# A change to a kernel

A Trainium2 kernel in Tile. Each change is traced through the code before it is run; then its result is given, and at the end why.

## The inputs

From the reference program:

~~~python
D_MODEL = 1024
BATCH = 1
SEQ = 256
DEPTH = 2
GRID_W = 64
CTX_LEN = 256
EPS = 1e-6
DEEPNORM_ALPHA = (2 * DEPTH) ** 0.25
DEEPNORM_BETA = (8 * DEPTH) ** -0.25
RET_HEADS = 8
RET_DK = 64
RET_DV = 128
RET_CHUNK = 128
RET_W = RET_HEADS * RET_DV
ATT_HEADS = 16
ATT_KV_HEADS = 4
ATT_DH = 64
ATT_W = ATT_HEADS * ATT_DH
Q_BLOCK = 128
ROPE_THETA = 10000.0
CONV_CH = 1024
CONV_K = 31
N_EXPERTS = 64
TOP_K = 8
N_GROUPS = 8
TOPK_GROUPS = 4
D_EXPERT = 256
D_SHARED = 256
ROUTED_SCALE = 2.5
MOE_BLOCK = 128
N_BRANCHES = 3
SPLIT_SIZES = (RET_HEADS * RET_DK, RET_HEADS * RET_DK, RET_W, RET_W,
               ATT_W, ATT_KV_HEADS * ATT_DH, ATT_KV_HEADS * ATT_DH,
               2 * CONV_CH, N_BRANCHES * D_MODEL)
D_IN = sum(SPLIT_SIZES)
kernel_name = 'hybrid_dit_retention_gqa_conformer_moe'
~~~

The reference program's inputs, by name, type and shape:

~~~text
x: float32 [1, 256, 1024]
c: float32 [1, 1024]
ctx: float32 [1, 256, 1024]
c_ctx: float32 [1024]
w_ada: float32 [2, 1024, 6144]
b_ada: float32 [2, 6144]
w_in: float32 [2, 1024, 9728]
ret_decay_logit: float32 [2, 2, 8]
att_q_norm: float32 [2, 64]
att_k_norm: float32 [2, 64]
conv_dw: float32 [2, 31, 1024]
conv_db: float32 [2, 1024]
conv_ln_g: float32 [2, 1024]
conv_ln_b: float32 [2, 1024]
w_ret_o: float32 [2, 1024, 1024]
w_att_o: float32 [2, 1024, 1024]
w_conv_o: float32 [2, 1024, 1024]
w_out: float32 [2, 1024, 1024]
ln1_g: float32 [2, 1024]
ln1_b: float32 [2, 1024]
w_router: float32 [2, 1024, 64]
router_bias: float32 [2, 64]
w_exp_gate: float32 [2, 64, 1024, 256]
w_exp_up: float32 [2, 64, 1024, 256]
w_exp_down: float32 [2, 64, 256, 1024]
w_sh_gate: float32 [2, 1024, 256]
w_sh_up: float32 [2, 1024, 256]
w_sh_down: float32 [2, 256, 1024]
ln2_g: float32 [2, 1024]
ln2_b: float32 [2, 1024]
~~~

## The kernel

This version passes the check below. Parts that the changes do not touch are left out, as marked.

~~~python
import numpy as np
from contextlib import ExitStack, contextmanager
import concourse.bass as bass
import concourse.tile as tile
from concourse import mybir
from concourse.bass import ds
from concourse.hw_specs import get_activation_tables
F32 = mybir.dt.float32
FR = mybir.dt.float32r
BF = mybir.dt.bfloat16
I32 = mybir.dt.int32
AF = mybir.ActivationFunctionType
OP = mybir.AluOpType
AX = mybir.AxisListType
PSUM = bass.MemoryType.PSUM
DRAM = bass.MemoryType.DRAM
D = 1024
T = 256
L = 2
EPS = 1e-6
ALPHA = (2 * L) ** 0.25
NE = 64
BIG = 3.0e38
CONV_BACK, QUERY_BACK = 300, 350
SHARE = {"ret": (1, 1), "att": (2, 2)}
LN_EXP = list(get_activation_tables("")).index("natural_log_exp_and_others")
CAPS = {0: [240, 204, 168, 164, 160, 152, 148, 144, 140, 128, 124, 120, 120, 116, 112, 112, 108, 104, 100, 100, 92, 92, 88,
# ... lines 28 to 32 left out
def spread(caps):
    kind = [(c > 64) + (c > 128) for c in caps]
    return sorted(range(NE), key=lambda s: ((kind[:s].count(kind[s]) + 0.5) / kind.count(kind[s]), s))
def blocks(cap):
    return [cap] if cap <= 128 else [128, cap - 128]
_C = {}
# ... lines 39 to 44 left out
NCONST = _off
S_RQ, S_RK, S_RV, S_RG, S_AQ, S_AK, S_AV, S_CU, S_GT = 0, 2, 4, 8, 12, 16, 17, 18, 26
def body(ctx, tc, A, out, dbg=None):
    nc = tc.nc
    pe, act, dve, pool, sp = nc.tensor, nc.scalar, nc.vector, nc.gpsimd, nc.sync
    def mkpool(name, bufs, space=None):
        kw = {} if space is None else {"space": space}
        return ctx.enter_context(tc.tile_pool(name=name, bufs=bufs, **kw))
# ... lines 53 to 56 left out
    def dump(name, ap):
        if dbg is not None and name in dbg:
            sp.dma_start(dbg[name], ap)
    nchunk = [0]
    def hilo(hi, lo, src, eng=dve):
        act.activation(hi, src, AF.Copy)
        eng.tensor_tensor(lo, src, hi, op=OP.subtract)
# ... lines 64 to 66 left out
    def split_on_pool(every):
        share.append(share[0])
        share[0] = every
        yield
        share[0] = share.pop()
    @contextmanager
    def weight_pool(name, raw, parts, own=False):
        with tc.tile_pool(name=name, bufs=1, reuse_waits="tile") as p:
            WP.append(dict(pool=p, raw=raw, parts=parts, own=own))
            yield
            WP.pop()
    def buffer(kind):
        scopes = [w for w in WP if w["own"]] if kind == "raw" else []
        scopes = scopes or WP
        i = turns[kind] % sum(w[kind] for w in scopes)
        turns[kind] += 1
        for w in scopes:
            if i < w[kind]:
                return w["pool"], w[kind]
            i -= w[kind]
    def load(ap):
        p, n = buffer("raw")
        w = p.tile([128, 2048], F32, name="raw", tag="raw", bufs=n)
        sp.dma_start(w, ap)
        return w
    def piece(w, j, nk):
        p, n = buffer("parts")
        hi, lo = (p.tile([128, 1024], FR, name=z, tag=z, bufs=n) for z in ("whi", "wlo"))
        nchunk[0] += 1
        hilo(hi, lo, w[:, j * 1024:j * 1024 + 1024], pool if share[0] and nchunk[0] % share[0] == 0 else dve)
        return tuple(z.rearrange("p (k n) -> p k n", k=nk) for z in (hi, lo))
    def chunk(ap, nk):
        w = load(ap) if isinstance(ap, bass.AP) else ap
        return [piece(w, j, nk) for j in range(2)]
    def slab(ap):
        return chunk(ap, 4)
    def w_ada(l, j):
        return A["w_ada"][l * 24 + j]
    cv = consts.tile([128, 8, 2], F32, name="cv")
    sp.dma_start(cv, A["cond"].rearrange("p (k n) -> p k n", k=8))
    FIRST = (0, 4, 1, 5, 2, 6, 3, 7)
    ctx.enter_context(weight_pool("weights", 2, 3))
    start = ctx.enter_context(ExitStack())
    start.enter_context(weight_pool("w_start", 6, 0))
    first = [load(w_ada(0, j)) for j in FIRST[:2]]
    cst = consts.tile([128, NCONST], F32, name="cst")
    sp.dma_start(cst, A["consts"])
    bT_ada = consts.tile([128, L, 6, 8], F32, name="bT_ada")
    sp.dma_start(bT_ada.rearrange("p l m k -> p (l m k)"), A["b_ada"])
    first += [load(w_ada(0, j)) for j in FIRST[2:4]]
    rows = []
    for t in range(4):
        rows.append(wk.tile([128, D], F32, name="row", tag="row", bufs=4))
        sp.dma_start(rows[t], A["tokens"][t * 128:t * 128 + 128])
    first += [load(w_ada(0, j)) for j in FIRST[4:]]
    def C(n, p=128):
        o, w = _C[n]
        return cst[:p, o:o + w]
    ident = C("ident")
    mean_d = consts.tile([128, 128], F32, name="mean_d")
    dve.memset(mean_d, 1.0 / D)
    mean_e = consts.tile([128, 128], F32, name="mean_e")
    dve.memset(mean_e, 1.0 / 128)
    ones_b = consts.tile([128, 128], BF, name="ones_b")
    dve.memset(ones_b, 1.0)
    upper_b = consts.tile([128, 128], BF, name="upper_b")
    dve.tensor_scalar(upper_b, C("iota"), C("eid"), None, op0=OP.is_gt)
    eps = consts.tile([128, 1], F32, name="eps")
# ... lines 135 to 139 left out
    def banks(*which):
        mms.append(which)
        yield
        mms.pop()
    def bank(tag="mm", bufs=1):
        if tag == "mm":
            mm_turn[mms[-1]] = i = mm_turn.get(mms[-1], -1) + 1
            tag = f"mm{mms[-1][i % len(mms[-1])]}"
        return ps.tile([128, 512], F32, name=tag, tag=tag, bufs=bufs)
    def mm(o, a, b, start, stop):
        ops = []
        for x, y in zip(a, b):
            ops += [(x[0], y[0]), (x[0], y[1])]
            if len(x) == 2:
                ops.append((x[1], y[0]))
        for i, (l_, r_) in enumerate(ops):
            pe.matmul(o, l_, r_, start=start and i == 0, stop=stop and i == len(ops) - 1)
    def rsqrt_small(P, o, var, n):
        v, a = (P.tile(list(o.shape), F32, name=z, tag="rs_" + z, bufs=2) for z in ("v", "a"))
        dve.tensor_scalar(v, var, n, EPS, op0=OP.mult, op1=OP.add)
        dve.tensor_scalar(o.bitcast(I32), v.bitcast(I32), 1, None, op0=OP.logical_shift_right)
        dve.tensor_scalar(o.bitcast(I32), o.bitcast(I32), -1.0, 1597463007.0, op0=OP.mult, op1=OP.add)
        for _ in range(3):
            dve.tensor_tensor(a, o, o, op=OP.mult)
            dve.scalar_tensor_tensor(a, a, -0.5, v, op0=OP.mult, op1=OP.mult)
            dve.scalar_tensor_tensor(o, a, 1.5, o, op0=OP.add, op1=OP.mult)
    def ln_exp_set():
        tc.keep_in_program_order(act.add_instruction(mybir.InstLoadActFuncSet(
            name=nc.get_next_instruction_name(), engine=mybir.EngineType.Activation, act_func_set_id=LN_EXP, ins=[], outs=[])))
    def rsqrt(o, var, n):
        act.activation(o, var, AF.Ln, bias=eps[:o.shape[0]], scale=n)
        act.activation(o, o, AF.Exp, scale=-0.5)
    act.activation(cv, cv, AF.Silu)
    modrow = dr.tile([L, 6, 16, 128], F32, name="modrow")
    modT = consts.tile([128, L, 6, 8, 2], F32, name="modT")
    for m in (1, 4):
        dve.tensor_scalar(bT_ada[:, :, m], bT_ada[:, :, m], 1.0, None, op0=OP.add)
    lnT = consts.tile([128, L * 4, 8], F32, name="lnT")
    sp.dma_start(lnT, A["lnT"].rearrange("p (i k) -> p i k", k=8))
    hb = consts.tile([128, 16, 512], FR, name="hb")
    def ada(l, chunks, loaded=()):
        done, last = {}, []
        def modulation(j, r):
            m, k0 = j // 4, 2 * (j % 4)
            q = bank("aux", 2)
            for i in range(2):
                pe.transpose(q[:, 2 * i:2 * i + 2], r[:, i * 128:i * 128 + 128], ident[:2, :2])
            dve.tensor_tensor(modT[:, l, m, k0:k0 + 2], q[:, :4].rearrange("p (a b) -> p a b", a=2),
                              bT_ada[:, l, m, k0:k0 + 2, None].to_broadcast([128, 2, 2]), op=OP.add)
            done[m] = done.get(m, 0) + 1
            if m > 1 and done[m] == 4:
                q = bank("aux", 2)
                pe.transpose(q[:16, :128], modT[:, l, m].rearrange("p k w -> p (k w)"), ident)
                s = wk.tile([16, 128], F32, name="modr", tag="modr")
                act.activation(s, q[:16, :128], AF.Copy)
                act.dma_start(modrow[l, m], s)
        for i, j in enumerate(chunks):
            w = loaded[i] if i < len(loaded) else load(w_ada(l, j))
            p = bank()
            r = wk.tile([2, 256], F32, name="adarow", tag="adarow", bufs=4)
            for k in range(8):
                pe.matmul(p[:2, :256], cv[:, k], w[:, k * 256:k * 256 + 256], start=k == 0, stop=k == 7)
            act.activation(r, p[:2, :256], AF.Copy)
            for c in last:
                modulation(*c)
            last = [(j, r)]
        modulation(*last[0])
    def bcast(P, ap, name, bufs=1):
        t = P.tile([128, D], F32, name=name, tag=name, bufs=bufs)
        sp.dma_start(t, ap.to_broadcast([128, D]))
        return t
    def mod_b(P, l, m, who, bufs=1):
        t = P.tile([128, D], F32, name=f"mod{m}", tag=f"mod{m}", bufs=bufs)
        ap = modrow[l:l + 1, m].rearrange("o (k w) c -> o w k c", w=2)[:, who]
        sp.dma_start(t.rearrange("p (k c) -> p k c", c=128), ap.to_broadcast([128, 8, 128]))
        return t
    lg = consts.tile([128, L * 16], F32, name="lg")
    sp.dma_start(lg, A["decay"].to_broadcast([128, L * 16]))
    e_, s_, s2, t_ = (consts.tile([128, L * 16], F32, name=n) for n in ("e_", "s_", "s2", "t_"))
# ... lines 219 to 231 left out
    lgx = consts.tile([128, 3, L * 8], F32, name="lgx")
# ... lines 233 to 237 left out
    h2d = dr.tile([512, D], F32, name="h2d")
    yd = dr.tile([512 + 128, D], F32, name="yd")
    gd = dr.tile([2, 8, 128, 512], F32, name="gd")
    xd = dr.tile([512, D], F32, name="xd")
    x1d = dr.tile([512, D], F32, name="x1d")
    def actt(name):
        return wk.tile([128, 512], F32, name=name, tag="act", bufs=3)
    def pool_of(name, side=None):
        return tc.tile_pool(name=name, bufs=1, reuse_waits="tile", side=side)
    def after_norm(l, m, ln):
        f = wk.tile([128, 2, 8, 2], F32, name="fuse", tag="fuse", bufs=1)
        g, b = (lnT[:, ln + i, :, None].to_broadcast([128, 8, 2]) for i in range(2))
        dve.tensor_tensor(f[:, 0], modT[:, l, m + 1], g, op=OP.mult)
        dve.tensor_tensor(f[:, 1], modT[:, l, m + 1], b, op=OP.mult)
        dve.tensor_tensor(f[:, 1], f[:, 1], modT[:, l, m], op=OP.add)
        return f[:, 0], f[:, 1]
    def enter(x, w, mod, hi, lo, halves=(0, 1)):
        for c in halves:
            p = bank("tr", 2)
            h_ = actt("h_")
            for k in range(4):
                ks = slice(k * 128, k * 128 + 128)
                pe.transpose(p[:, ks], x[:, c * 512 + k * 128:c * 512 + k * 128 + 128], ident)
            for k in range(4):
                ks = slice(k * 128, k * 128 + 128)
                f, b = (z[:, 4 * c + k, w:w + 1] for z in mod)
                act.activation(h_[:, ks], p[:, ks], AF.Identity, bias=b, scale=f)
            hilo(hi[:, 4 * c:4 * c + 4], lo[:, 4 * c:4 * c + 4], h_.rearrange("p (k n) -> p k n", k=4))
    def enter_mix(x, t, mod, halves=(0, 1)):
        ts = slice(t * 128, t * 128 + 128)
        enter(x, t // 2, mod, hb[:, 0:8, ts], hb[:, 8:16, ts], halves)
    def row(name):
        return wk.tile([128, D], F32, name=name, tag="row", bufs=4)
    h4 = lambda z: z.rearrange("p a (h e) -> p a h e", e=64)
    def rope(P, o, src):
        nh = src.shape[2]
        c_ = cosT[:, :, None, :].to_broadcast([128, 2, nh, 32])
        s__ = sinT[:, :, None, :].to_broadcast([128, 2, nh, 32])
        x1, x2 = src[:, :, :, 0:32], src[:, :, :, 32:64]
        for o_, y1, y2, op in ((o[:, :, :, 0:32], c_, s__, OP.subtract), (o[:, :, :, 32:64], s__, c_, OP.add)):
            tmp = P.tile([128, 2, nh, 32], F32, name="rtmp", tag="rtmp", bufs=2)
            dve.tensor_tensor(o_, x1, y1, op=OP.mult)
            dve.tensor_tensor(tmp, x2, y2, op=OP.mult)
            dve.tensor_tensor(o_, o_, tmp, op=op)
    ready = {}
    def mix(l):
        hT = [(hb[:, k], hb[:, 8 + k]) for k in range(8)]
        NQ = 512 if l == 0 else T
        NT = NQ // 128
        NS = NQ // T
        def wi(s):
            return ready.pop((l, s), None) or slab(A["w_in"][l * 38 + s])
        def wo(i, s):
            return slab(A["w_o"][(l * 4 + i) * 4 + s])
        def projT(w, n):
            o = [bank(), bank()]
            for h in range(2):
                for c in range(2):
                    mm(o[c][:, :n], [tuple(z[:, k, c * 128:c * 128 + 128] for z in w[h]) for k in range(4)],
                       [tuple(z[:, :n] for z in hT[4 * h + k]) for k in range(4)], h == 0, h == 1)
            return o
        def proj(w, src, nt):
            o = [bank().rearrange("p (a b) -> p a b", a=2) for _ in range(nt // 2)]
            for t in range(nt):
                for h in range(2):
                    mm(o[t // 2][:, t % 2], [tuple(z[:, t * 128:t * 128 + 128] for z in src[4 * h + k]) for k in range(4)],
                       [tuple(z[:, k] for z in w[h]) for k in range(4)], h == 0, h == 1)
            return o
        merged, early = [], set()
        with pool_of(f"mix{l}") as M:
            def newT():
                return [tuple(M.tile([128, NQ], FR, name="bT", tag="bT", bufs=16) for _ in range(2)) for _ in range(8)]
            def gates(br, s, ahead=False):
                gate = projT(wi(S_GT + br * 4 + s), NQ)
                sg = []
                for i in range(2):
                    sg.append(actt("sg")[:, :NQ])
                    act.activation(sg[i], gate[i][:, :NQ], AF.Copy if ahead else AF.Sigmoid)
                    if ahead:
                        act.dma_start(gd[br, 2 * s + i, :, :NQ], sg[i])
                        early.add((br, s))
                return sg
            def merge(br, bT, between=None):
                for s in range(4):
                    if between and s == 3:
                        between()
                    if (br, s) in early:
                        sg = []
                        for i in range(2):
                            sg.append(actt("sg")[:, :NQ])
                            act.dma_start(sg[i], gd[br, 2 * s + i, :, :NQ])
                            act.activation(sg[i], sg[i], AF.Sigmoid)
                    else:
                        sg = gates(br, s)
                    w = wo(br, s)
                    b = [bank(), bank()]
                    for h in range(2):
                        for c in range(2):
                            mm(b[c][:, :NQ], [tuple(z[:, k, c * 128:c * 128 + 128] for z in w[h]) for k in range(4)],
                               [bT[4 * h + k] for k in range(4)], h == 0, h == 1)
                    for i in range(2):
                        if len(merged) < 8:
                            if i == 0:
                                mg = row("mg")
                            m = mg[:, i * NQ:i * NQ + NQ]
                            dve.tensor_tensor(m, b[i][:, :NQ], sg[i], op=OP.mult)
                            merged.append(m)
                        else:
                            m = merged[2 * s + i]
                            dve.tensor_tensor(sg[i], b[i][:, :NQ], sg[i], op=OP.mult)
                            (dve if br == 1 and s == 3 else pool).tensor_tensor(m, m, sg[i], op=OP.add)
            with pool_of(f"conv{l}") as PC:
                conv_tile, conv_norm, conv_out = conv(l, PC, NQ, NS, lambda t: projT(wi(S_CU + t), NQ), newT)
                with pool_of(f"ret{l}") as P, split_on_pool(SHARE["ret"][l]):
                    bT = newT()
                    for p in retention(l, P, NQ, NS, NT, lambda s, nt: proj(wi(s), hT, nt),
                                       lambda s: projT(wi(s), NQ), bT):
                        conv_tile(2 * p)
                        conv_tile(2 * p + 1)
                    merge(0, bT, conv_norm)
                merge(2, conv_out(newT()))
            with pool_of(f"att{l}") as P, split_on_pool(SHARE["att"][l]):
                bT = newT()
                for p in attention(l, P, NQ, NS, NT, lambda s, nt: proj(wi(s), hT, nt), bT):
                    ada(l, range(8 + 4 * p, 12 + 4 * p))
                    if l == 0:
                        ada(1, FIRST[2 * p:2 * p + 2])
                    gates(1, p, True)
                merge(1, bT)
        return merged
    def stats(x_):
        st = wk.tile([128, 2, 6], F32, name="bst", tag="bst")
        mv = wk.tile([128, 2], F32, name="mv", tag="mv")
        for i in range(2):
            dve.bn_stats(st[:, i], x_[:, i * 512:i * 512 + 512])
        dve.bn_aggr(mv, st)
        return mv
    def root(mv):
        y = wk.tile([128, 1], F32, name="ny", tag="ny")
        rsqrt(y, mv[:, 1:2], 1.0)
        return y
    def normalise(x_, mv, y):
        dve.tensor_scalar(x_, x_, mv[:, 0:1], y, op0=OP.subtract, op1=OP.mult)
    def norm(x_):
        mv = stats(x_)
        v, y, a = (wk.tile([128, 1], F32, name=z, tag=z) for z in ("nv", "ny", "na"))
        dve.tensor_scalar(v, mv[:, 1:2], EPS, None, op0=OP.add)
        dve.tensor_scalar(y.bitcast(I32), v.bitcast(I32), 1, None, op0=OP.logical_shift_right)
        dve.tensor_scalar(y.bitcast(I32), y.bitcast(I32), -1.0, 1597463007.0, op0=OP.mult, op1=OP.add)
        for three in (3.0, 12.0, 768.0):
            dve.scalar_tensor_tensor(a, y, y, v, op0=OP.mult, op1=OP.mult)
            dve.scalar_tensor_tensor(y, a, -three, y, op0=OP.add, op1=OP.mult)
        dve.tensor_scalar(y, y, -1.0 / 8192, None, op0=OP.mult)
        normalise(x_, mv, y)
    def conv(l, P, NQ, NS, proj_t, newT):
        cpk = P.tile([128, 8, 34], F32, name="cpk")
        sp.dma_start(cpk, A["conv"][l].rearrange("p (t n) -> p t n", t=8))
        v = lambda z: z.rearrange("p (s n) -> p s n", s=NS)
        ys = []
        def conv_tile(t):
            pa, pg = proj_t(t)
            sg = actt("sg")[:, :NQ]
            act.activation(sg, pg[:, :NQ], AF.Sigmoid)
            G = P.tile([128, NS, T + 30], F32, name="G", tag="G", bufs=2)
            pool.memset(G[:, :, 0:15], 0.0)
            pool.memset(G[:, :, T + 15:], 0.0)
            dve.tensor_tensor(G[:, :, 15:T + 15], v(pa[:, :NQ]), v(sg), op=OP.mult)
            y = P.tile([128, NQ], F32, name="cy", tag="cy", bufs=8)
            dve.tensor_scalar(v(y), G[:, :, 0:T], cpk[:, t, 0:1], cpk[:, t, 31:32], op0=OP.mult, op1=OP.add)
            with tc.high_priority(offset=-CONV_BACK):
                for j in range(1, 31):
                    dve.scalar_tensor_tensor(v(y), G[:, :, j:j + T], cpk[:, t, j:j + 1], v(y), op0=OP.mult, op1=OP.add)
            ys.append(y)
        def conv_norm():
            def mean_of(zs):
                p = bank("aux", 2)
                pe.matmul(p[:, :NQ], mean_d, zs, start=True, stop=True)
                return p[:, :NQ]
            total, rs = (P.tile([128, NQ], F32, name=n) for n in ("csum", "crs"))
            pool.tensor_tensor(total, ys[0], ys[1], op=OP.add)
            for y in ys[2:]:
                pool.tensor_tensor(total, total, y, op=OP.add)
            mean = mean_of(total)
            for t in range(8):
                dve.tensor_tensor(ys[t], ys[t], mean, op=OP.subtract)
                sq = rs if t == 0 else actt("sq")[:, :NQ]
                act.activation(sq, ys[t], AF.Square)
                if t:
                    dve.tensor_tensor(rs, rs, sq, op=OP.add)
            ln_exp_set()
            rsqrt(rs, mean_of(rs), 1.0)
            for t in range(8):
                dve.tensor_tensor(ys[t], ys[t], rs, op=OP.mult)
                act.activation(ys[t], ys[t], AF.Silu, bias=cpk[:, t, 33:34], scale=cpk[:, t, 32:33])
        def conv_out(bT):
            for t in range(8):
                hilo(bT[t][0], bT[t][1], ys[t])
            return bT
        return conv_tile, conv_norm, conv_out
    def retention(l, P, NQ, NS, NT, proj_r, proj_t, bT):
        delta = C("delta").rearrange("p (j i) -> p j i", j=2)
        def two(name, dt=F32):
            return P.tile([128, 2, T], dt, name=name, tag=name, bufs=2)
# ... lines 441 to 457 left out
        for half in range(2):
            qT, kT = [], []
            for s0, nt, dst in ((S_RQ, NT, qT), (S_RK, 4, kT)):
# ... lines 461 to 465 left out
                for pr in range(2):
# ... lines 467 to 469 left out
                    hi = P.tile([128, nt * 128], FR, name="rqk", tag=f"rqk{s0}", bufs=4)
                    lo = P.tile([128, nt * 128], FR, name="rqk", tag=f"rqk{s0}", bufs=4)
                    hilo(hi[:, :nt * 128], lo[:, :nt * 128], p[:, :nt * 128])
                    dst.append((hi, lo))
            for pr in range(2):
                vb = proj_r(S_RV + half * 2 + pr, 4)
                vh, vl = (wk.tile([128, 4, 256], FR, name=n, tag="row", bufs=4) for n in ("vh", "vl"))
                for i in range(2):
                    h = lambda z: z.rearrange("p a (h e) -> p a h e", h=2)
                    vs, vc = P.tile([128, 2, 2], F32, name="vs", tag="vs", bufs=2), actt("vc").rearrange("p (a b) -> p a b", a=2)
# ... lines 480 to 485 left out
                for hh in range(2):
                    rgs.append(P.tile([128, NQ], F32, name="rg", tag="rg", bufs=2))
                    act.activation(rgs[hh], gt[hh][:, :NQ], AF.Silu)
                ln_exp_set()
                for hh in range(2):
# ... lines 491 to 496 left out
                    for w in range(NS):
                        qs = slice(w * T, w * T + T)
                        pairs = [(0, ml), (1, mx)] if w == 0 else [(1, ml)]
                        for ip, (kp, mk) in enumerate(pairs):
                            s_p = bank("tr", 2)
                            for j in range(2):
                                js = slice(kp * T + j * 128, kp * T + j * 128 + 128)
                                mm(s_p[:, j * T:j * T + T], [tuple(z[o:o + 64, js] for z in kT[pr])],
                                   [tuple(z[o:o + 64, qs] for z in qT[pr])], True, True)
                            a, ah, al = actt("sa").rearrange("p (j i) -> p j i", j=2), two("sah", FR), two("sal", FR)
                            dve.scalar_tensor_tensor(a, s_p.rearrange("p (j i) -> p j i", j=2), 0.125, mk,
# ... lines 508 to 512 left out
                    y = P.tile([128, NQ], F32, name="ry", tag="ry", bufs=2)
                    sq = actt("sq")[:, :NQ]
                    act.activation(sq, yp[:, :NQ], AF.Square)
                    vp = bank("aux", 2)
                    pe.matmul(vp[:, :NQ], mean_e, sq, start=True, stop=True)
                    rs = actt("rs")[:, :NQ]
                    rsqrt(rs, vp[:, :NQ], 1.0)
# ... lines 520 to 523 left out
    def attention(l, P, NQ, NS, NT, proj_r, bT):
        nrm = P.tile([128, 2, 64], F32, name="nrm")
        sp.dma_start(nrm.rearrange("p a e -> p (a e)"), A["qk_norm"][l:l + 1].to_broadcast([128, 128]))
        dve.tensor_scalar(nrm[:, 0], nrm[:, 0], 0.125, None, op0=OP.mult)
        def heads(s, nt, which):
            bs = [h4(b) for b in proj_r(s, nt)]
            nb = len(bs)
            z = P.tile([128, 4, 256], F32, name="z", tag="z", bufs=2)
            zn = P.tile([128, 512], F32, name="P", tag="P", bufs=4).rearrange("p (a n) -> p a n", a=2)
            ss, rr = (P.tile([128, 2, 2, 4], F32, name=n, tag=n, bufs=2) for n in ("ss", "rr"))
# ... lines 534 to 544 left out
        def turned(z, pr, nt, n, tag, bufs):
            p = bank("tr", 2)
            for t in range(nt):
                pe.transpose(p[:, t * 128:t * 128 + 128], z[:, t, pr * 128:pr * 128 + 128], ident)
            hi = P.tile([128, n], FR, name=tag, tag=tag, bufs=bufs)
            lo = P.tile([128, n], FR, name=tag, tag=tag, bufs=bufs)
            hilo(hi, lo, p[:, :n])
            return hi, lo
# ... lines 553 to 555 left out
        vh = P.tile([128, 4, 256], FR, name="avh")
        vl = P.tile([128, 4, 256], FR, name="avl")
        for i in range(2):
            hilo(vh[:, 2 * i:2 * i + 2], vl[:, 2 * i:2 * i + 2], vb[i])
        def queries(s):
            z = heads(S_AQ + s, NT, 0)
            return [turned(z, pr, NT, NQ, "aqT", 8) for pr in range(2)]
        qT = {0: queries(0)}
        for s in range(4):
            g = s // 2
            for pr in range(2):
# ... lines 567 to 573 left out
                for w in range(NS):
# ... lines 575 to 578 left out
                    for hh in range(2):
                        o = 64 * hh
                        pth = P.tile([128, 4, T], FR, name="pth", tag="pth", bufs=2)
                        ptl = P.tile([128, 4, T], FR, name="ptl", tag="ptl", bufs=2)
                        for qt in range(2):
                            qs = slice(w * T + qt * 128, w * T + qt * 128 + 128)
                            s_p = bank("aux", 2)[:, :nk * 128]
                            mm(s_p, [(qh[o:o + 64, qs], ql[o:o + 64, qs])],
                               [tuple(z_[o:o + 64, k0 * 128:512] for z_ in kT[g])], True, True)
                            st = P.tile([128, 2], F32, name="st", tag="st", bufs=4)
                            dve.tensor_reduce(st[:, 0:1], s_p, axis=AX.X, op=OP.max, negate=True)
                            pr_ = P.tile([128, 512], F32, name="P", tag="P", bufs=4)[:, :nk * 128]
                            act.activation(pr_, s_p, AF.Exp, bias=st[:, 0:1], accum_out=st[:, 1:2])
# ... lines 592 to 599 left out
                        mm(ob[:, hh], [(vh[:, k0 + k, vs], vl[:, k0 + k, vs]) for k in range(nk)],
                           [(pth[:, k], ptl[:, k]) for k in range(nk)], True, True)
                    for hh in range(2):
                        o = 64 * hh
                        qs = slice(w * T, w * T + T)
                        hilo(dst[0][o:o + 64, qs], dst[1][o:o + 64, qs], ob[o:o + 64, hh])
    def moe(l, merged, x_src):
        NT = 4 if l == 0 else 2
        NQ = NT * 128
        NS = NT // 2
        caps = CAPS[l]
        seq = spread(caps)
        with pool_of(f"moe{l}") as K, ExitStack() as es:
            def keep(name, shape, dt=F32):
                return K.tile(shape, dt, name=name)
# ... lines 615 to 619 left out
            rowp = [[K.tile([128, D], FR, name=f"row{z}{t}") for z in range(2)] for t in range(NT)] if gather else []
            routing = es.enter_context(ExitStack())
            Y = routing.enter_context(pool_of(f"rows{l}"))
            routing.enter_context(weight_pool(f"w_out{l}", 0, 5 - l))
            R = routing.enter_context(pool_of(f"route{l}"))
            def rt(name, shape, dt=F32):
                return R.tile(shape, dt, name=name)
# ... lines 627 to 640 left out
            def choose(t):
# ... lines 642 to 645 left out
                lg2 = R.tile([128, 64], F32, name="lg2", tag="lg2", bufs=2)
# ... lines 647 to 650 left out
                top, gs, gt, gm, et, gsum = (R.tile([128, n], F32, name=z, tag=z, bufs=2) for z, n in (
# ... lines 652 to 676 left out
            def weights(src, j):
                return chunk(src[:, j * 2048:j * 2048 + 2048], 2)
            def halves_gu(w, h, o, xh):
                for i in range(2):
                    mm(o, [xh(4 * h + 2 * i + k) for k in range(2)], [tuple(z[:, k] for z in w[i]) for k in range(2)],
                       h == 0 and i == 0, h == 1 and i == 1)
            def swiglu(o, b, n):
                sg = K.tile([128, 256], F32, name="sgl", tag="sgl", bufs=2)
                act.activation(sg[:n], b[:n, 0:256], AF.Silu)
                dve.tensor_tensor(o[:n], b[:n, 256:512], sg[:n], op=OP.mult)
            def hidden_T(hid, n):
                p = bank("tr", 2)
                for f in range(2):
                    pe.transpose(p[:, f * n:f * n + n], hid[:n, f * 128:f * 128 + 128], ident[:n, :n])
                return p[:, :2 * n].rearrange("p (f n) -> p f n", f=2)
            def hid_tiles():
                return [K.tile([128, 2, 128], FR, name="hid2", tag="hid2", bufs=4) for _ in range(2)]
            def dense(src, hx, use):
                w, sh = [weights(src, j) for j in range(2)], {}
                def up(t):
                    o = bank()
                    for h in range(2):
                        halves_gu(w[h], h, o, lambda k: hx(t, k))
                    hid = K.tile([128, 256], F32, name="hid", tag="hid", bufs=2)
                    swiglu(hid, o, 128)
                    sh[t] = hid_tiles()
                    hilo(*sh[t], hidden_T(hid, 128))
                def down(t):
                    if len(w) < 3:
                        w.append(weights(src, 2))
                    for c in range(2):
                        o = bank()
                        mm(o, [tuple(z[:, f] for z in sh[t]) for f in range(2)],
                           [tuple(z[:, f] for z in w[2][c]) for f in range(2)], True, True)
                        use(t, c, o)
                return up, down
            gb, bb = bcast(Y, A["ln"][l, 0:1], "lng"), bcast(Y, A["ln"][l, 1:2], "lnb")
            rowm = {}
            def by_rows(t):
                if t % 2 == 0:
                    rowm.update({m: mod_b(Y, l, m, t // 2) for m in (4, 3)})
                dve.tensor_tensor(xr[t], xr[t], gb, op=OP.mult)
                pool.tensor_tensor(xr[t], xr[t], bb, op=OP.add)
                act.dma_start(x1d[t * 128:t * 128 + 128], xr[t])
                h_ = Y.tile([128, D], F32, name="h2")
                dve.tensor_tensor(h_, xr[t], rowm[4], op=OP.mult)
                pool.tensor_tensor(h_, h_, rowm[3], op=OP.add)
                act.dma_start(h2d[t * 128:t * 128 + 128], h_)
                if gather:
                    hilo(*rowp[t], h_)
            ysh = {}
            def put(t, c, o):
                if c == 0:
                    ysh[t] = row("ysh")
                act.activation(ysh[t][:, c * 512:c * 512 + 512], o, AF.Copy)
                if c == 1:
                    act.dma_start(yd[t * 128:t * 128 + 128], ysh[t])
            def shared(*tiles):
                if not steps:
                    with split_on_pool(1):
                        steps.extend(dense(A["w_shared"][l], lambda t, k: tuple(z[:, k] for z in h2T[t]), put))
                for t in tiles:
                    steps[0](t)
                    with split_on_pool(1):
                        steps[1](t)
# ... lines 742 to 781 left out
            ep = bank("aux", 2)
            pe.matmul(ep[0:1, 0:64], C("eid", 64), perm, start=True, stop=True)
            dve.tensor_copy(eid, ep[0:1, 0:64])
            pp = bank("aux", 2)
# ... lines 786 to 795 left out
            for src, dst in ((gateT, gts), (posT, pos)):
                q = bank("aux", 2)
                for t in range(NT):
                    pe.matmul(q[:, t * 64:t * 64 + 64], src[:, t * 128:t * 128 + 128], perm, start=True, stop=True)
                act.activation(dst, tiles(q), AF.Copy)
            pool.tensor_copy(vals[:, :, :, 0], C("tok")[:, :NT, None].to_broadcast([128, NT, 64]))
# ... lines 802 to 806 left out
            op_ = bank("aux", 2)
            pe.matmul(op_[:, 0:1], mean_e, ov, start=True, stop=True)
            dve.tensor_scalar(ovi, op_[:, 0:1], 128.0, None, op0=OP.mult)
            dve.tensor_tensor(over, over, gts, op=OP.mult)
            def blk(s):
                return blocks(caps[seq[s]])
            GN = 8
# ... lines 814 to 830 left out
            def one_hot(s, to=None):
                ohs[s] = []
                for b, n in enumerate(blk(s)):
                    if to is None:
                        oh = K.tile([128, NT, 128], F32, name="oh", tag="oh", bufs=2)[:, :, :n]
                    else:
                        n = times(n) * 64
                        oh = to[:, :, first_slot[s, b]:first_slot[s, b] + n]
                    dve.scalar_tensor_tensor(oh, C("iota")[:, None, :n].to_broadcast([128, NT, n]), b * 128.0,
                                             pos[:, :, seq[s]:seq[s] + 1].to_broadcast([128, NT, n]),
                                             op0=OP.add, op1=OP.is_equal)
                    ohs[s].append(oh if to is None else oh.bitcast(F32))
            def new_tables():
                pend.append(bank("aux", 2))
                dve.memset(pend[0][:, :3 * (GN + 1)], 0.0)
            def table(s, flush=False):
# ... lines 847 to 856 left out
                tab = K.tile([128, GN + 1, 3], F32, name="tab", tag="tab", bufs=6)
                act.activation(tab[:, :m], pend[0][:, :3 * m].rearrange("p (s c) -> p s c", c=3), AF.Copy)
                ix = K.tile([128, GN + 1, 2], I32, name="ix", tag="ix", bufs=6)
                fx = K.tile([128, GN + 1], F32, name="fx", tag="fx", bufs=2)
# ... lines 861 to 867 left out
            def one_hots(j):
                if j < len(batches):
                    ohb[j] = K.tile([128, NT, 256], FR, name="ohb", tag="ohb", bufs=2)
                    new_tables()
                    for s in batches[j]:
                        one_hot(s, ohb[j])
            def tables(j):
                if j < len(batches):
                    for s in batches[j]:
                        table(s, s == batches[j][-1])
# ... lines 878 to 892 left out
            n_raw = 6 if gather else 7
            es.enter_context(weight_pool(f"w_moe{l}", n_raw, 0, True))
            if gather:
                WP[0]["own"] = True
                n_raw += WP[0]["raw"]
            turns["raw"] = 0
# ... lines 899 to 906 left out
            def ahead(n_raw, n_parts):
                while len(raws) < min(n_raw, len(order)):
                    s, j = order[len(raws)]
                    if s not in regs:
                        regs[s] = sp.value_load(eid[0:1, seq[s]:seq[s] + 1], min_val=0, max_val=63)
                    src = A["w_exp"][ds(regs[s] + l * 64, 1)].rearrange("o p n -> p (o n)")
                    raws.append(load(src[:, j * 2048:j * 2048 + 2048]))
                while len(parts) < min(n_parts, 256):
                    q = len(parts)
                    c = index[q // 4, q % 4 // 2]
                    ahead(c + 1, 0)
                    parts.append(piece(raws[c], q % 2, 2))
            LP, LR = 3, 6
# ... lines 920 to 923 left out
            if not gather:
                for i in range(2):
                    w = WP[0]["pool"].tile([128, 2048], F32, name="raw", tag="raw", bufs=WP[0]["raw"])
                    xgs += [w[:, :D], w[:, D:]]
                E = es.enter_context(pool_of(f"slots{l}"))
                for i in range(2):
                    xgs.append(E.tile([128, D], F32, name=f"xg{i}"))
            turn, nslot = [0], [0]
            def fetch(ix, rows_):
                xg = xgs[turn[0] % len(xgs)]
                turn[0] += 1
                pool.indirect_dma_start(out=xg[:rows_], out_offset=None, in_=h2d[:],
                                        in_offset=bass.IndirectOffsetOnAxis(ap=ix[:rows_, 0:1], axis=0))
                return xg
            def slot():
                nslot[0] += 1
                return hb[:, nslot[0] % 16].rearrange("p (k n) -> p k n", k=4)
# ... lines 941 to 974 left out
            def picked(j, s):
                def block(b, n):
                    f = 2 * first_slot[s, b]
                    if n <= 64:
                        return lambda k: (hb[:, 8 * (j % 2) + k, f:f + 128],)
                    return lambda k: tuple(hb[:, 8 * (j % 2) + k, f + z:f + z + n] for z in (0, 128))
                return [block(b, n) for b, n in enumerate(blk(s))]
            def take(s, i):
                q = 4 * s + i
                ahead(index[s, i // 2] + LR, q + LP + 1)
                return parts[q]
            def start(s):
                if s >= 64:
                    return
                xhs[s] = [fetch(tabs[s][b][1], n) for b, n in enumerate(blk(s))]
            def finish_in(s):
                if s < 64:
                    xhs[s] = [turned(xg, n) for xg, n in zip(xhs[s], blk(s))]
            def gate_up(s, i):
                if s >= 64:
                    return
                if i == 0:
                    os_[s] = [bank() for _ in blk(s)]
                w = take(s, i)
                for b, n in enumerate(blk(s)):
                    xh = xhs[s][b]
                    mm(os_[s][b][:128 if n <= 64 else n], [xh(2 * i + k) for k in range(2)],
                       [tuple(z[:, k] for z in w) for k in range(2)], i == 0, i == 3)
            def activate(s):
# ... lines 1004 to 1006 left out
                for b, n in enumerate(blk(s)):
                    o = os_[s][b]
                    hid = E.tile([128, 256], F32, name="hidp", tag="hidp", bufs=3)
# ... lines 1010 to 1017 left out
            def turn_hidden(s):
                if s < 0:
                    return
                shs[s] = []
                for hid, n in zip(hids[s], blk(s)):
                    n = max(n, 64)
                    hT_ = E.tile([128, 2, 128], F32, name="hT_", tag="hT_", bufs=4)
                    act.activation(hT_[:, :, :n], hidden_T(hid, n), AF.Copy)
                    shs[s].append(hT_)
# ... lines 1027 to 1043 left out
            def general():
# ... lines 1045 to 1059 left out
                with tc.For_i(0, 64, 1) as s:
                    e = sp.value_load(eid[0:1, ds(s, 1)], min_val=0, max_val=63)
                    gcol = K.tile([128, 4], F32, name="gcol", tag="gcol", bufs=2)
                    dve.tensor_copy(gcol[:, :NT], over[:, :, ds(s, 1)].rearrange("p t o -> p (t o)"))
                    def add(t, c, o):
                        cs = slice(c * 512, c * 512 + 512)
                        dve.scalar_tensor_tensor(acc[t][:, cs], o, gcol[:, t:t + 1], acc[t][:, cs],
                                                 op0=OP.mult, op1=OP.add)
# ... lines 1068 to 1082 left out
            with tc.If(flag > 0):
                with weight_pool(f"x_moe{l}", 1, 0, True):
                    general()
            turns["raw"] = 0
            E = es.enter_context(pool_of(f"hidden{l}"))
# ... lines 1088 to 1116 left out
                    gate_up(s, 2)
                    gate_up(s, 3)
                    activate(s)
                    if not gather and n + 1 < 64:
                        one_hot(n + 1)
                    if gather and s < 64 and i == 0:
                        one_hots(j + 2)
                    down(s - 1)
            es.close()
            WP[0]["own"] = False
            with pool_of(f"post{l}") as P:
                fs = [P.tile([128, D], F32, name=f"f{t}") for t in range(NT)]
                gb, bb = (P.tile([128, D], F32, name=n) for n in ("lng", "lnb"))
                xs = [P.tile([128, D], F32, name=f"x{t}") for t in range(NT)]
                if l + 1 < L:
                    mod = after_norm(l + 1, 0, 4 * l + 2)
                def add(t, eng):
                    eng.tensor_tensor(fs[t], fs[t], g5[t // 2], op=OP.mult)
                    dve.scalar_tensor_tensor(xs[t], xs[t], ALPHA, fs[t], op0=OP.mult, op1=OP.add)
                def leave(t, eng):
                    dve.tensor_tensor(xs[t], xs[t], gb, op=OP.mult)
                    eng.tensor_tensor(xs[t], xs[t], bb, op=OP.add)
                    act.dma_start((xd if l + 1 < L else out)[t * 128:t * 128 + 128], xs[t])
                with tc.manual_schedule():
                    if l + 1 < L:
                        w = load(A["w_in"][(l + 1) * 38 + S_RQ])
                    for t in range(NT):
                        sp.dma_start(xs[t], x1d[t * 128:t * 128 + 128])
                    g5 = [mod_b(P, l, 5, w_, NS) for w_ in range(NS)]
                    for t in range(NT):
                        sp.dma_start(fs[t], yd[t * 128:t * 128 + 128])
                    for i, z in ((2, gb), (3, bb)):
                        sp.dma_start(z, A["ln"][l, i:i + 1].to_broadcast([128, D]))
                    ln_exp_set()
                    if l + 1 < L:
                        ready[l + 1, S_RQ] = [piece(w, j, 4) for j in range(2)]
                    add(0, dve)
                    mv = [stats(xs[0])]
                    ys_ = [root(mv[0])]
                    add(1, pool)
                    if l + 1 < L:
                        normalise(xs[0], mv[0], ys_[0])
                        mv.append(stats(xs[1]))
                        enter_mix(xs[0], 0, mod, (0,))
                        ys_.append(root(mv[1]))
                        enter_mix(xs[0], 0, mod, (1,))
                        normalise(xs[1], mv[1], ys_[1])
                        enter_mix(xs[1], 1, mod)
                    else:
                        mv.append(stats(xs[1]))
                        ys_.append(root(mv[1]))
                        normalise(xs[0], mv[0], ys_[0])
                        leave(0, pool)
                        normalise(xs[1], mv[1], ys_[1])
                        leave(1, dve)
                for t in range(2, NT):
                    add(t, pool if t % 2 else dve)
                    m_ = stats(xs[t])
                    normalise(xs[t], m_, root(m_))
                    enter_mix(xs[t], t, mod)
                if l + 1 < L:
                    with tc.high_priority(offset=-100):
                        for t in range(NT):
                            leave(t, pool)
    xT = start.enter_context(pool_of("tokens")).tile([128, 8, 512], F32, name="xT")
    for t in range(4):
        for c in range(2):
            p = bank("tr", 2)
            for k in range(4):
                pe.transpose(p[:, k * 128:k * 128 + 128], rows[t][:, (4 * c + k) * 128:(4 * c + k) * 128 + 128], ident)
            dve.tensor_copy(xT[:, 4 * c:4 * c + 4, t * 128:t * 128 + 128], p.rearrange("p (k n) -> p k n", k=4))
    ada(0, FIRST, first)
    for k in range(8):
        h_ = actt("h_")
        for w in range(2):
            ws = slice(w * T, w * T + T)
            f, b = (modT[:, 0, m, k, w:w + 1] for m in (1, 0))
            act.activation(hb[:, k, ws], xT[:, k, ws], AF.Identity, bias=b, scale=f)
            dve.tensor_scalar(h_[:, ws], xT[:, k, ws], f, b, op0=OP.mult, op1=OP.add)
        dve.tensor_tensor(hb[:, 8 + k], h_, hb[:, k], op=OP.subtract)
    with pool_of("start") as P:
        z = P.tile([128, D], F32, name="z0")
        pool.memset(z, 0.0)
        act.dma_start(yd[512:640], z)
    start.close()
    for l in range(L):
        with weight_pool(f"w_mix{l}", l, l):
            merged = mix(l)
        moe(l, merged, A["tokens"] if l == 0 else xd)
def constants():
    c = np.zeros((128, NCONST), np.float32)
    def put(n, v):
        o, w = _C[n]
        c[:, o:o + w] = v
    p = np.arange(128)
    put("ident", np.eye(128))
    put("iota", np.arange(128)[None])
    put("tok", np.arange(4)[None] * 128 + p[:, None])
    put("eid", p[:, None])
    put("caps0", np.array(CAPS[0])[None])
    put("caps1", np.array(CAPS[1])[None])
    f32 = np.float32
    inv = (f32(10000.0) ** (-np.arange(16, dtype=f32) / f32(16))).astype(f32)
    t = np.arange(T)
    r_, c_ = (t // 64).astype(f32), (t % 64).astype(f32)
    ang = np.concatenate([r_[:, None] * inv, c_[:, None] * inv], 1).astype(f32)
    put("cos", np.cos(ang).reshape(2, 128, 32).transpose(1, 0, 2).reshape(128, 64))
    put("sin", np.sin(ang).reshape(2, 128, 32).transpose(1, 0, 2).reshape(128, 64))
    j = (np.arange(2)[None, :, None] * 128 + p[:, None, None])
    i = np.arange(256)[None, None, :]
    put("delta", (i - j).reshape(128, 512))
    put("dummy", 512 + p[:, None])
    return c
def pack(i):
    g = {k: np.asarray(v) for k, v in i.items()}
    def slabs(w):
        l, d, n = w.shape
        return w.reshape(l, 8, 128, n // 256, 256).transpose(0, 3, 2, 1, 4).reshape(l * (n // 256), 128, 2048)
    a = {}
    a["consts"] = constants()
    a["tokens"] = np.concatenate([g["x"][0], g["ctx"][0]], 0)
    cc = np.stack([g["c"][0], g["c_ctx"]], -1)
    a["cond"] = cc.reshape(8, 128, 2).transpose(1, 0, 2).reshape(128, 16)
    a["w_ada"] = slabs(g["w_ada"])
    a["b_ada"] = g["b_ada"].reshape(L * 48, 128).T
    w = g["w_in"]
    cu = w[:, :, 4608:6656].reshape(L, D, 2, 8, 128).transpose(0, 1, 3, 2, 4).reshape(L, D, 2048)
    aq = w[:, :, 3072:4096].reshape(L, D, 2, 2, 4, 64).transpose(0, 1, 2, 4, 3, 5).reshape(L, D, 1024)
    ao = g["w_att_o"].reshape(L, 2, 2, 4, 64, D).transpose(0, 1, 3, 2, 4, 5).reshape(L, D, D)
    a["w_in"] = slabs(np.concatenate([w[:, :, :3072], aq, w[:, :, 4096:4608], cu, w[:, :, 6656:]], 2))
    wo = np.stack([g["w_ret_o"], ao, g["w_conv_o"], g["w_out"]], 1)
    a["w_o"] = slabs(wo.reshape(L * 4, D, D))
    a["decay"] = g["ret_decay_logit"].reshape(1, L * 16)
    a["qk_norm"] = np.concatenate([g["att_q_norm"], g["att_k_norm"]], 1)
    cp = np.concatenate([g["conv_dw"], g["conv_db"][:, None], g["conv_ln_g"][:, None], g["conv_ln_b"][:, None]], 1)
    a["conv"] = cp.transpose(0, 2, 1).reshape(L, 8, 128, 34).transpose(0, 2, 1, 3).reshape(L, 128, 272)
    a["ln"] = np.stack([g["ln1_g"], g["ln1_b"], g["ln2_g"], g["ln2_b"]], 1)
    a["lnT"] = a["ln"].reshape(L * 4, 8, 128).transpose(2, 0, 1).reshape(128, L * 32)
    a["w_router"] = g["w_router"].reshape(L, 8, 128, 64).transpose(0, 2, 1, 3).reshape(L, 128, 512)
    a["router_bias"] = g["router_bias"]
    def ffn(wg, wu, wd):
        n = wg.shape[0]
        gu = np.concatenate([wg, wu], -1).reshape(n, 8, 128, 512).transpose(0, 2, 1, 3).reshape(n, 128, 4096)
        return np.concatenate([gu, wd.reshape(n, 2, 128, 2, 512).transpose(0, 2, 3, 1, 4).reshape(n, 128, 2048)], 2)
    a["w_exp"] = ffn(*(g[k].reshape((L * NE,) + g[k].shape[2:]) for k in ("w_exp_gate", "w_exp_up", "w_exp_down")))
    a["w_shared"] = ffn(g["w_sh_gate"], g["w_sh_up"], g["w_sh_down"])
    return {k: np.ascontiguousarray(v) for k, v in a.items()}
def kernel(**inputs):
    import concourse.bacc as bacc
    from concourse.bass_utils import run_bass_kernel_spmd
    a = pack(inputs)
    nc = bacc.Bacc("TRN2", target_bir_lowering=False, num_devices=1)
    A = {k: nc.dram_tensor(f"in_{k}", v.shape, mybir.dt.from_np(v.dtype), kind="ExternalInput").ap() for k, v in a.items()}
    out = nc.dram_tensor("out_0", (T, D), F32, kind="ExternalOutput").ap()
    with tile.TileContext(nc) as tc, ExitStack() as ctx:
        body(ctx, tc, A, out)
    r = run_bass_kernel_spmd(nc, [{f"in_{k}": v for k, v in a.items()}], core_ids=[0])
    return np.asarray(r.results[0]["out_0"]).reshape(1, T, D)
~~~

## The check

Each version is built for the chip and then run in the instruction-level simulator with its race detector on. The run must end, and the outputs must be finite and agree with the reference within bounds. A version can fail by a data race, a semaphore race, a deadlock, NaN or inf, wrong values, a read of memory that it has not written, or a refusal by the build. The simulator fills memory that was never written with NaN and refuses most reads of bytes that still belong to an earlier tile. Tile gives a tile its slot at its first write; tiles of one tag take their slots in the order in which the code first writes them, while other ready work may be reordered; a deadlock over slots is found when the kernel is built.

## Change 1, to the kernel above

~~~diff
--- before.py
+++ after.py
@@ -359,10 +359,8 @@
             with pool_of(f"att{l}") as P, split_on_pool(SHARE["att"][l]):
                 bT = newT()
                 for p in attention(l, P, NQ, NS, NT, lambda s, nt: proj(wi(s), hT, nt), bT):
-                    ada(l, range(8 + 4 * p, 12 + 4 * p))
-                    if l == 0:
-                        ada(1, FIRST[2 * p:2 * p + 2])
-                    gates(1, p, True)
+                    if l: ada(l, range(8 + 4 * p, 12 + 4 * p))
+                    if l: gates(1, p, True)
                 merge(1, bT)
         return merged
     def stats(x_):
~~~

### Trace

1. The diff has one hunk, in the attention loop of `mix(l)`.
   - `ada(l, range(8 + 4 * p, 12 + 4 * p))` now runs only for l = 1. It touches `modT[:, l, m]`, `modrow[l, m]`, tags `adarow`, `modr`, `raw`, and banks `mm*` and `aux`.
   - `if l == 0: ada(1, FIRST[2 * p:2 * p + 2])` is removed. It wrote `modT[:, 1, 0]` and `modT[:, 1, 1]`.
   - `gates(1, p, True)` now runs only for l = 1. It touches `gd[1, ...]`, `early`, tag `act`, and the weight tags.

2. Which chunks does each call cover? In `ada`, `m, k0 = j // 4, 2 * (j % 4)`. At start, `ada(0, FIRST, first)` with FIRST = (0, 4, 1, 5, 2, 6, 3, 7) writes `modT[:, 0, 0]` and `modT[:, 0, 1]`. In the loop, p = 0 gives j = 8..11, so m = 2; p = 1 gives m = 3; p = 2 gives m = 4; p = 3 gives j = 20..23, so m = 5. The removed second call took FIRST[0:2] up to FIRST[6:8] over p = 0..3, that is m = 0 and 1 of layer 1.

3. Who else writes `modrow[0, 2..5]`? The only store in the printed code is `act.dma_start(modrow[l, m], s)`, inside `ada` and guarded by `m > 1 and done[m] == 4`. The printed calls of `ada` are the start call, which has m = 0, 1 only, and the loop. With `if l:` false at l = 0, `modrow[0, 2]` to `modrow[0, 5]` are never written by printed code. `modrow` is `dr.tile([L, 6, 16, 128], ...)`, a DRAM tile that no input fills.

4. Is `modrow[0, ...]` read at l = 0? In `moe(0, ...)`, `by_rows(t)` at t = 0 runs `rowm.update({m: mod_b(Y, l, m, t // 2) for m in (4, 3)})`, and `mod_b` issues `sp.dma_start(..., ap.to_broadcast([128, 8, 128]))` from `modrow[0:1, 4]`. The tail runs `g5 = [mod_b(P, l, 5, w_, NS) for w_ in range(NS)]`, reading `modrow[0, 5]`. These reads are printed and unconditional, apart from the call of `by_rows`, which stands in lines left out. The `g5` read is fully printed. So bytes that no instruction wrote are read.

5. Who writes `modT[:, 1, 0]` and `modT[:, 1, 1]` now? `after_norm(l + 1, 0, 4 * l + 2)` at l = 0 reads `modT[:, 1, 1]` and `modT[:, 1, 0]`, the first through `dve.tensor_tensor(f[:, 0], modT[:, l, m + 1], g, op=OP.mult)`. The removed call was their only writer; the surviving `ada(1, range(8, 24))` starts at m = 2, and runs later in `mix(1)`. This is a second never-written read, in SBUF, with both operands printed.

6. Could a guard elsewhere supply the values? `modT` is allocated from `consts` as one tile and has no memset; `dve.tensor_scalar(bT_ada[:, :, m], ...)` touches the bias tile only. `modulation` is the sole writer. Nothing fills the gap.

7. Does the gate removal at l = 0 break anything? In `merge(1, bT)`, `(br, s) in early` is false for l = 0, since `early` is a fresh set in each `mix`. The else arm runs `sg = gates(br, s)` with Sigmoid straight from `gate[i]`. Values are the same; `gd[1]` is neither written nor read. At l = 1 the path is as before: store from ACT, reload on ACT, then Sigmoid. That part closes on the else arm.

8. Slots for the inline gates: `sg` tiles come from tag `act` with 3 buffers, two per s. Both are consumed by the `dve` and `pool` operations on `m` before the next trip needs more. Branches 0 and 2 already use this arm with the same tags, and at `br == 1` the only other consumer is `pool.tensor_tensor(m, m, sg[i], op=OP.add)`, which does not wait on a later gate. No cycle is visible.

9. Does the tile framework refuse a read of a tile never written, before any simulation? Tile gives a slot at first write. `modT` and `modrow` are single tiles that do get first writes (`modT[:, 0, ...]` at start, `modrow[1, ...]` only in `mix(1)`). For `modrow`, the read in `moe(0)` precedes every write of the tile in program order. Whether the build or the simulator reports this is not settled by the printed lines.

10. Would NaN surface as such? The simulator fills unwritten memory with NaN, so an unchecked read would carry NaN through `h2`, the router and `fs`. The check also names a read of unwritten memory, which stands at the DMA read, ahead of any arithmetic on the result; for this DRAM tile the report may be either.

11. Ranking: the read of `modrow[0, m]` in `moe(0)` comes first and is certain on every schedule; `modT[:, 1, 0:2]` follows at the tail of layer 0. The gate change is harmless. The forecast is a failure by reading memory never written, with NaN as the lesser alternative.

Verdict before the run: it reads memory that it has not written, or goes out of bounds (chance of passing: 2 in 100).

### Result

The version read memory that it had not written, or went out of bounds.

~~~text
RuntimeError: Attempt to read data for sbuf tensor modT_114 (id: 26) accessed memory that's uninitialized
~~~

## Why change 1 failed

Another version passed the same check. Against the failing version:

~~~diff
--- before.py
+++ after.py
@@ -1184,6 +1184,8 @@
                 pe.transpose(p[:, k * 128:k * 128 + 128], rows[t][:, (4 * c + k) * 128:(4 * c + k) * 128 + 128], ident)
             dve.tensor_copy(xT[:, 4 * c:4 * c + 4, t * 128:t * 128 + 128], p.rearrange("p (k n) -> p k n", k=4))
     ada(0, FIRST, first)
+    ada(0, range(8, 24))
+    ada(1, FIRST)
     for k in range(8):
         h_ = actt("h_")
         for w in range(2):
~~~

The rule, from the check and the message: SBUF bytes that an operation such as `dve.tensor_tensor` reads must be written before they are read. `modT` is filled only by `modulation` inside `ada`. The start call `ada(0, FIRST, first)` covers chunks 0 to 7, so m = 0 and 1 of layer 0. The old loop covered 8 to 23 of layer 0 and, through `ada(1, FIRST[2 * p:2 * p + 2])`, chunks 0 to 7 of layer 1. The change guards the first with `if l:` and deletes the second. In layer 0, `modT[:, 0, 2:6]` and `modT[:, 1, 0:2]` therefore stay unwritten.

The message names the tensor, not the instruction. A printed reader that must hit this is `after_norm(l + 1, 0, 4 * l + 2)` at l = 0, which reads `modT[:, 1, 1]` and `modT[:, 1, 0]`. A likely earlier reader is an `after_norm` on layer 0 in left-out lines of `moe`.

`ada(0, range(8, 24))` and `ada(1, FIRST)` write all of these before the layers start, and also `modrow[0, 2]` to `modrow[0, 5]`. That is a cure, not a silenced check. On hardware the result would be wrong: by the code, stale bytes become the scale and shift of layer 1's input.

The trace in hindsight. Step 5 decided it: it found `modT[:, 1, 0:2]` without a writer and a printed reader. It left out `modT[:, 0, 2:6]`, equally unwritten.
Step 11 is false in "the read of `modrow[0, m]` in `moe(0)` comes first": the message names `modT`, so its main suspect was not what was reported.
Step 8 is false in "the only other consumer is `pool.tensor_tensor`": at br 1, s = 3 the code picks `dve`.
Step 9's doubt is settled: the build did not refuse; the simulator reported a read of `modT`, and neither named `modrow`. Step 10's NaN alternative did not come first. Step 10 is also not borne out in "which stands at the DMA read": the message names the SBUF tensor `modT`, and none of its printed readers is a DMA.
Step 4 rested partly on the left-out call of `by_rows`. The `modrow` fault is real by the code, was not reported, and the passing version writes those rows.

To carry over. When a change guards or removes a call that fills slices of a shared table, list the indices every remaining call writes per layer and match them with each reader, including a reader that already takes the next layer's slice.
